# A change to a kernel

A Trainium2 kernel in raw Bass. Each change is traced through the code before it is run; then its result is given, and at the end why.

## The inputs

From the reference program:

~~~python
D_MODEL = 1024
BATCH = 1
SEQ = 512
DEPTH = 2
N_MIXERS = 2
PLE_DIM = 256
ATT_HEADS = 16
ATT_HEAD_DIM = 64
ATT_WIDTH = ATT_HEADS * ATT_HEAD_DIM
QUERY_BLOCK = 128
REC_HEADS = 8
REC_KEY_DIM = 128
REC_VAL_DIM = 128
REC_WIDTH = REC_HEADS * REC_KEY_DIM
REC_VWIDTH = REC_HEADS * REC_VAL_DIM
CHUNK = 64
N_ATT_LAYERS = (DEPTH + 1) // 2
N_REC_LAYERS = DEPTH // 2
EPS = 1e-6
DEPTH_2 = 1
HEAD_DIM = 64
N_HEADS_A = 8
N_HEADS_B = 8
WIDTH_A = N_HEADS_A * HEAD_DIM
WIDTH_B = N_HEADS_B * HEAD_DIM
ROPE_DIM = HEAD_DIM // 4
ROPE_THETA = 500000.0
IDX_HEADS = 8
IDX_DIM = 64
TOPK_MAX = 256
BLOCK_Q = 128
D_FF = 4 * D_MODEL
IN_SPLITS = (WIDTH_A, WIDTH_A, WIDTH_A,
             WIDTH_B, WIDTH_B, WIDTH_B,
             IDX_HEADS * IDX_DIM, IDX_DIM,
             IDX_HEADS,
             D_MODEL, D_MODEL)
IN_COLS = sum(IN_SPLITS)
_drawn_inputs = setup_inputs
def setup_inputs(seed=0):
    out = dict(first_inputs(seed))
    for name, value in second_inputs(seed + 1).items():
        if name != "x":
            out[name + "_2"] = value
    return out
def setup_inputs(seed=0):
    import zlib
    import numpy as np
    out = dict(_drawn_inputs(seed))
    spreads = {}
    factors = {'b_ada_2': 4.807, 'g_post_mix_2': 3.677, 'g_pre_ffn_2': 3.712, 'g_post_ffn_2': 3.82}
    for name, (base, spread) in spreads.items():
        noise = np.random.default_rng([zlib.crc32(name.encode()), seed]).standard_normal(out[name].shape)
        drawn = base * np.exp(spread * noise) if base else spread * noise
        out[name] = __import__('jax').numpy.asarray(drawn.astype(out[name].dtype))
    for name, factor in factors.items():
        out[name] = (out[name] * factor).astype(out[name].dtype)
    return out
~~~

## The kernel

This version passes the check below. Parts that the changes do not touch are left out, as marked.

~~~python
from contextlib import ExitStack
import numpy as np
import concourse.bass as bass
from concourse import mybir
P = 128
T = 512
TT = T // P
D = 1024
KT = D // P
G = 512
HD = 64
NEG = -3.0e38
EPS = 1e-6
TOPK = min(256, T // 4)
# ... lines 15 to 20 stand in the diff
KOFF = [0, 128, 384, 768]
SPREAD = {4: [(), (0, 1, 2), (3, 4, 5), (6, 7)], 2: [(0, 1, 2), (3, 4, 5, 6, 7)]}
F32 = mybir.dt.float32
F32R = mybir.dt.float32r
I32 = mybir.dt.int32
ALU = mybir.AluOpType
ACT = mybir.ActivationFunctionType
AX = mybir.AxisListType
TV = "DDDDADDADDAA"
TV_T, TV_V = (0, 2, 5, 8), (4, 7, 10, 11)
MID = "AAAADDDDAAAADDDD"
MID_T = (4, 6, 12, 14)
def out_stages(l, extra):
    return [(f"outa{l}", "DDDD", 2, 0, 0), (f"pt{l}", "DD", 0, 0, 0), *extra, (f"outb{l}", "DDDD", 2, 0, 0),
            (f"mid{l}", MID, 2, 0, 0), (f"pg{l}", "A" * 8, 4, 8, 0)]
STAGES = [
    ("tv0", "AAAA", 2, 0, 0), ("v0", "AAAA", 2, 0, 0), ("fl0", "A", 0, 0, 0), ("q0", "A" * 8, 4, 0, 0), ("ka0", "AAAA", 2, 0, 0),
    ("ada_r", "A", 0, 0, 0), ("kb0", "AAAA", 2, 0, 0), ("ada_c", "A", 0, 0, 0), ("g0", "", 4, 0, 0),
    *out_stages(0, []),
    ("tv1", TV, 2, 0, 0), ("v1", "AAAA", 2, 0, 0), ("fq1", "A" * 16, 8, 8, 0), ("ada_l", "D", 0, 0, 0), ("g1", "", 4, 0, 0),
    *out_stages(1, [("modt", "A", 0, 0, 0)]),
    ("tv2", TV, 2, 0, 0), ("qi2", "AAAAAAADDDAA", 2, 4, 0), ("vb2", "AAAAAAA" * 4, 2, 0, 0), ("qka2", "A" * 16, 4, 8, 0),
    ("b2", "A" * 8, 4, 0, 0), ("ga2", "", 4, 0, 0), ("gb2", "", 4, 0, 0), ("merge2", "A" * 16, 4, 16, 8),
    ("outa2", "DDDD", 2, 0, 0), ("outb2", "DDDD", 2, 0, 0), ("norm3", "D" * 8 + "AAAA", 2, 4, 4),
    ("ffn", "AAAADDDDDDDD" * 7 + "D" * 8, 30, 28, 28),
]
BASE, WHO, _at = {}, "", [0, 0, 0, 0]
for _name, _who, *_use in STAGES:
    BASE[_name] = tuple(_at)
    WHO += _who
    _at = [a + b for a, b in zip(_at, [len(_who), *_use])]
CHUNKS = _at[1]
SLOTS = 3
def stk(i, e, u):
    return 6 * i + 2 * (2 - u) + e + 1
class Chain:
    def __init__(self, eng, sem):
        self.eng, self.sem, self.n = eng, sem, 0
    def mark(self, ins):
        self.n += 1
        ins.then_inc(self.sem, 1)
    def wait(self):
        self.eng.wait_ge(self.sem, self.n)
    def after(self, ins):
        self.mark(ins)
        self.wait()
def build(nc, a):
    ctx = ExitStack()
    with ctx:
        def sb(name, shape, dt=F32):
            return ctx.enter_context(nc.sbuf_tensor(name, shape, dt))
        def sem(name):
            return ctx.enter_context(nc.semaphore(name))
        h = sb("h", [P, TT, D])
        slots_at = nc.sbuf_base
        slots = sb("slots", [P, 4 * 4096])
        at = {x: slots_at + 4 * 4096 * j for j, x in enumerate("ABCD")}
        slot = {x: slots[:, 4096 * j:4096 * j + 4096] for j, x in enumerate("ABCD")}
        feat = {x: slot[x][:, :].rearrange("p (k t) -> p k t", k=KT) for x in "ABCD"}
# ... lines 80 to 85 left out
        wk = nc.alloc_sbuf_tensor_at("work_hi", [P, KT, T], F32, offset=y_at)
        wl = nc.alloc_sbuf_tensor_at("work_lo", [P, KT, T], F32, offset=yl_at)
        raw, wh, wlo = [], [], []
        for s in range(SLOTS):
            raw_at = nc.sbuf_base
            raw.append(sb(f"w_raw{s}", [P, 4, G]))
            wlo.append(nc.alloc_sbuf_tensor_at(f"w_lo{s}", [P, 4, G], F32R, offset=raw_at))
            wh.append(sb(f"w_hi{s}", [P, 4, G], F32R))
        beside_h = [x[:, :, :].rearrange("p a (b c) -> p (a b) c", b=2) for x in wh]
        beside_l = [x[:, :, :].rearrange("p a (b c) -> p (a b) c", b=2) for x in wlo]
        beside_r = [x[:, :, :].rearrange("p a (b c) -> p (a b) c", b=2) for x in raw]
        ev_at = nc.sbuf_base
        ev = sb("ev", [P, 4, T])
        grow_at = nc.sbuf_base
        grow = sb("gain_row", [P, D])
        mask_at = nc.sbuf_base
        mask = sb("causal_mask", [P, T])
        stick = nc.alloc_sbuf_tensor_at("stick_sums", [P, 2 * P], F32R, offset=grow_at)
        grow_r = nc.alloc_sbuf_tensor_at("stick_hi0", [P, G], F32R, offset=grow_at + 4 * G)
        ev_r = nc.alloc_sbuf_tensor_at("stick_hi1", [P, 2, T], F32R, offset=ev_at + 8 * T)
        mask_r = nc.alloc_sbuf_tensor_at("stick_hi2", [P, T], F32R, offset=mask_at)
        stick_lo = nc.alloc_sbuf_tensor_at("stick_lo", [P, 6, T], F32R, offset=at["A"])
        ident = sb("ident", [P, P])
        small = sb("small_columns", [P, P + KT])
        gain0 = small[:, P:P + KT]
        modc, c_col = small[:, 0:48], small[:, 48:56]
        g_mix, g_post_mix, g_ffn, g_post_ffn = (small[:, 56 + 8 * j:64 + 8 * j] for j in range(4))
        lb_in = small[:, 88:104].rearrange("p (l k) -> p l k", l=2)
        ocol, bfc, sel, eps = small[:, 104:105], small[:, 105:106], small[:, 106:122], small[:, 122:123]
        mods = nc.dram_tensor("mod_rows", (6, D), F32)
        lbc = sb("lb_cols", [P, 6, KT])
        stat = sb("stat", [P, 64])
        stat2 = sb("stat2", [P, 32])
        sel_neg = sb("head_select_neg", [P, 16], F32R)
        m8 = sb("max8", [P, 8])
        one_in_32 = sb("one_in_32", [P, 34])
        perm = slot["D"][:, 3072:3200]
        rope = [slot["D"][:, 2048:2560], slot["D"][:, 2560:3072]]
        dup, perm_dup = slot["D"][:, 3200:3328], slot["D"][:, 3328:3456]
        wki = slot["B"][:, 2 * D:3 * D].rearrange("p (k n) -> p k n", k=KT)
        wki_h = nc.alloc_sbuf_tensor_at("w_ki_hi", [P, KT, P], F32R, offset=at["B"] + 12288)
        wki_l = nc.alloc_sbuf_tensor_at("w_ki_lo", [P, KT, P], F32R, offset=at["B"] + 8192)
        ki_raw = feat["A"][:, 7, :]
        idx_r = [feat["B"][:, j, :] for j in range(4)]
        x_cols = feat["D"]
        ada_w = [wk[:, 0:4, :], wk[:, 4:8, :], wl[:, 0:4, :]]
        ada_acc = [wl[:, j, :] for j in range(4, 8)] + [ev[:, j, :] for j in range(4)] + [wl[:, j, :] for j in range(4, 8)]
        ada_rows = ada_acc[0]
        msum = ev[:, 0, 0:48]
        tok_p = slot["C"][:, 0:1024].rearrange("p (t d) -> p t d", t=TT)
        junk = [slot["C"][:, 2048 + D * j:3072 + D * j] for j in range(2)]
        mod_rows = slot["C"][0:48, 1024:1152]
        p_h = nc.alloc_sbuf_tensor_at("p_hi", [P, 2, T], F32R, offset=at["D"])
        p_l = nc.alloc_sbuf_tensor_at("p_lo", [P, 2, T], F32R, offset=at["D"] + 4096)
        g_row, s_row = slot["B"][:, 0:D], slot["B"][:, D:2 * D]
        g_row3, s_row3 = slot["A"][:, 0:D], slot["A"][:, D:2 * D]
        wfl = slot["B"][:, 3 * D:4 * D].rearrange("p (k n) -> p k n", k=KT)
        wfl_h = nc.alloc_sbuf_tensor_at("w_fl_hi", [P, KT, P], F32R, offset=at["B"] + 4096)
# ... lines 144 to 150 stand in the diff
        stk_lo = [[stick_lo[:, 3 * e + u, :] for u in range(3)] for e in range(2)]
        isc = slot["A"][:, 2048:3328]
        level = ev[:, 0, 0:192].rearrange("p (l s) -> p l s", l=6).bitcast(I32)
        r_sc = [wk[:, 4 + e, :] for e in range(2)]
        def gate1(tile):
            return wk[:, 6 + tile, :] if tile < 2 else feat["A"][:, tile - 2, :]
        r_f2 = wk[:, 0:4, :].rearrange("p a (b c) -> p (a b) c", b=2)
        r_tree = wl[:, 0:4, :].rearrange("p a (b c) -> p (a b) c", b=2)
        r_kt = [wl[:, 4 + e, 0:384] for e in range(2)]
        r_st = [[wl[:, 4 + e, 384:512]] + [wl[:, 6, (2 * e + j) * P:(2 * e + j + 1) * P] for j in range(2)] for e in range(2)]
        r_junk = wl[:, 7, 0:2 * P]
        r_near = [wl[:, 7, (2 + e) * P:(3 + e) * P] for e in range(2)]
        bias_k = nc.alloc_sbuf_tensor_at("bias_k", [P, T], F32R, offset=at["D"] + 2048 * 4)
        fox_s = [[ev[:, e, :], ev[:, 2 + e, :], feat["D"][:, 5 + e, :]] for e in range(2)]
        fox_p = [[feat["D"][:, 2 * j + e, :] for j in range(2)] for e in range(2)]
        top_s = [[ev[:, e, :], ev[:, 2 + e, :], wl[:, 4 + e, :]] for e in range(2)]
        top_p = [[wk[:, 4 + 2 * j + e, :] for j in range(2)] for e in range(2)]
        nmax, esum, rsum = stat[:, 16:24], stat[:, 48:56], stat[:, 56:64]
        ps = ctx.enter_context(nc.psum_tensor("banks", [P, 8, 512], F32))
        w_landed = [sem(f"w_landed{s}") for s in range(SLOTS)]
        w_split, w_ready, w_free = sem("w_split"), sem("w_ready"), sem("w_free")
        bank_full, free = sem("bank_full"), {"A": sem("free_act"), "D": sem("free_dve")}
        ev_free, hi_done = sem("ev_free"), sem("hi_done")
        const_in, late_in = sem("const_in"), sem("late_in")
        dve_self, act_self = sem("dve_self"), sem("act_self")
        stored = sem("stored")
        S = {}
        def sg(name):
            if name not in S:
                S[name] = sem(name)
            return S[name]
        def emptied(n):
            return free[WHO[n]], WHO[:n + 1].count(WHO[n])
        def cols(w, c0, n=G, k0=0, kn=4):
            return w[k0 * P:(k0 + kn) * P, c0:c0 + n].rearrange("(k p) n -> p k n", p=P)
        win0, wout0 = a["att_w_in"][0], a["att_w_out"][0]
        win1, wout1 = a["rec_w_in"][0], a["rec_w_out"][0]
        win2, wout2 = a["w_in_2"][0], a["w_out_2"][0]
        wada = a["w_ada_2"][0]
        wff1, wff2 = a["w_ff1_2"][0], a["w_ff2_2"][0]
        def rows_of_chunk(c):
            return 2 if c in [BASE[f"mid{l}"][1] + n for l in range(2) for n in range(2)] else 4
        ctx.enter_context(nc.allow_non_contiguous_dma(reason="small columns of gains"))
        block = ctx.enter_context(nc.Block())
        @block.sync
        def _(sp):
            count = [0]
            def slot_of():
                c = count[0]
                if c >= SLOTS:
                    sp.wait_ge(w_free, c - SLOTS + 1)
                count[0] += 1
                return c % SLOTS
            def load(src, kn=4):
                s = slot_of()
                sp.dma_start(raw[s][:, 0:kn, :], src).then_inc(w_landed[s], 16)
            def load_groups(w, n, c0=0):
# ... lines 208 to 222 left out
            first = [2 * D, 2 * D + G, 0, G, D, D + G]
            for j in range(4):
# ... lines 225 to 227 left out
                sp.dma_start(raw[s][:, 2 * (j % 2):2 * (j % 2) + 2, :], cols(win0, first[0], k0=2 * j, kn=2))\
# ... lines 229 to 231 left out
            for adas in (0, 0, 3, 0, 0, 4, 3, 3, 3, 0):
# ... lines 233 to 235 left out
                load(cols(win0, first[count[0] // 2], k0=4 * (count[0] % 2)))
# ... lines 237 to 275 left out
        @block.gpsimd
# ... lines 277 to 288 left out
        @block.tensor
        def _(pe):
# ... lines 291 to 394 left out
            def attention(x, pairs, bias, side, probs, turned, q_of, k_of, v_of):
                steps, per = 4 * pairs, pairs // 2
                for t in range(steps + 3):
                    if t < steps:
                        i, q = divmod(t, 4)
# ... lines 400 to 422 left out
                    if t >= 3:
                        b = t - 3
                        i, q = divmod(b, 4)
# ... lines 426 to 547 left out
            for i in range(4):
                q_, k_ = [feat["A"][:, 2 * i + e, :] for e in range(2)], [feat["C"][:, 2 * i + e, :] for e in range(2)]
                for s in range(8):
                    for e in range(2):
# ... lines 552 to 565 left out
                        for unit in [u] if u < 8 else [] if u == 8 else [u - 1] if u < 15 else []:
                            beside("g1", 2 * i + unit // 8, unit % 8)
# ... lines 568 to 578 left out
                for unit in (14, 15):
                    beside("g1", 2 * i + unit // 8, unit % 8)
# ... lines 581 to 606 left out
            def rope_group(n, c):
                group(n, c, True)
                for m in range(4):
                    permuted(n + 4 + m, n + m, perm, ev[:, m, :])
# ... lines 611 to 620 left out
            permuted(n + 5, n, perm, ev[:, 0, :])
            permuted(n + 6, n + 1, perm, ev[:, 1, :])
# ... lines 623 to 628 left out
            permuted(n + 10, n + 2, perm, ev[:, 2, :])
            permuted(n + 11, n + 3, perm, ev[:, 3, :])
            n, c, _, _ = BASE["vb2"]
            for m in range(TT):
                wait_bank(n)
                for ch in range(2):
                    if m == 0:
                        pe.wait_ge(w_ready, c + (ch - 1))
                    for k in range(4):
                        mm = three(bank(n), (c + ch) % SLOTS, k, xh, xl, 4 * ch + k, m, False, ch == 0 and k == 0, ch == 1 and k == 3)
                    if ch == 0 and m == TT - 1:
                        mm.then_inc(w_free, 1)
                mm.then_inc(bank_full, 1)
                if m == TT - 1:
                    pe.drain().then_inc(w_free, 1)
                pe.wait_ge(sg("ki_ready"), 1)
                pe.wait_ge(ev_free, BASE["qi2"][2] + 5 + m)
                for q in range(1, TT):
                    kw = (q + 1) * P
                    for e in range(2):
                        wait_bank(n + 2 * q + e - 1)
                    for e in range(2):
                        hs = slice(HD * e, HD * e + HD)
                        pe.matmul(bank(n + 2 * q + e - 1)[:, 0:kw], feat["A"][hs, m, q * P:q * P + P], ki_raw[hs, 0:kw],
                                  start=True, stop=True).then_inc(bank_full, 1)
                n += 7
            n0, c0, u0, _ = BASE["qka2"]
            for g in range(2):
                rope_group(n0 + 8 * g, c0 + 2 * g)
            n0, c0, _, _ = BASE["b2"]
            for g in range(2):
                group(n0 + 4 * g, c0 + 2 * g, True)
            all_banks_free("merge2")
            attention("top", 4, False, "ga2", top_s, top_p, lambda i: feat["B"][:, i, :], lambda i: feat["B"][:, 4 + i, :],
                      lambda j, hd: tok["C"][:, j, HD * hd:HD * hd + HD])
            def unit_bank(e, j, t0):
                u, o = STK_UNIT[j]
                return ps[:, 3 * e + u, o + (t0 - j) * P:o + (TT - j) * P]
            def stick_scores(i, j, stop):
                qs, ks = feat["D"][:, i, :], feat["D"][:, 4 + i, :]
                for e in range(2):
                    hs = slice(HD * e, HD * e + HD)
                    mm = pe.matmul(unit_bank(e, j, j), ks[hs, j * P:j * P + P], qs[hs, j * P:T], start=True, stop=stop)
                    if stop and j < 3:
                        mm.then_inc(sg("stk_z"), 1)
            def stick_first(i, u):
                if i > 0:
                    pe.wait_ge(sg("stk_att"), stk(i - 1, 1, u))
                for j in [j for j in reversed(range(TT)) if STK_UNIT[j][0] == u]:
                    stick_scores(i, j, True)
            def stick_sums(i, j):
                pe.wait_ge(sg("stk_sp"), stk(i, 1, STK_UNIT[j][0]))
                stick_scores(i, j, False)
                for e in range(2):
                    for j2 in range(j, TT):
                        u, o = STK_UNIT[j2]
                        cut = slice(o, o + (TT - j2) * P)
                        pe.matmul(unit_bank(e, j, j2), tri if j2 == j else ones, stk_hi[e][u][:, cut], start=False, stop=False)
# ... lines 687 to 711 stand in the diff
                    for e in range(2):
                        hs, v0 = slice(HD * e, HD * e + HD), G + i * P + HD * e
                        u, o = STK_UNIT[j]
                        pe.wait_ge(sg("stk_att"), stk(i, e, u))
# ... lines 716 to 723 stand in the diff
            for g in range(4):
                group(n0 + 4 * g, c0 + g, True, act_h=yh, act_l=yl, a0=4 * (g % 2), chunks=1)
            groups("outa2", 1, False, ready=(sg("merged"), 0))
            group_by_halves(BASE["outb2"][0], BASE["outb2"][1], xh, xl)
            n0, c, _, _ = BASE["norm3"]
            for t in range(2):
                turn(n0 + 2 * t, t, tok["D"], (sg("norm3_xn"), t + 1))
            def half_of(half, m, ch):
                cut, s, w = slice(2 * half * P, 2 * half * P + 2 * P), (c + ch) % SLOTS, slice(m * P, m * P + P)
                out = bank(n0 + 8 + m)[:, cut]
                for k in range(4):
                    pe.matmul(out, wh[s][:, k, w], xh[:, 4 * ch + k, cut], start=ch == 0 and k == 0, stop=False)
                    pe.matmul(out, wh[s][:, k, w], xl[:, 4 * ch + k, cut], start=False, stop=False)
                    mm = pe.matmul(out, wlo[s][:, k, w], xh[:, 4 * ch + k, cut], start=False, stop=ch == 1 and k == 3)
                return mm
            pe.wait_ge(*emptied(n0 + 3))
            for ch in range(2):
                pe.wait_ge(w_ready, c + (ch - 1))
                for m in range(4):
                    half_of(0, m, ch)
                turn(n0 + 4 + 2 * ch, 2 + ch, tok["D"], (sg("norm3_xn"), ch + 3))
            pe.wait_ge(*emptied(n0 + 7))
            for m in range(4):
                half_of(1, m, 0)
                half_of(1, m, 1).then_inc(bank_full, 1)
            for ch in range(2):
                pe.drain().then_inc(w_free, 1)
            n, c, _, _ = BASE["ffn"]
            u0 = BASE["norm3"][2]
            for i in range(1, 9):
                if i < 8:
                    group(n, c, True)
                    n, c = n + 4, c + 2
                if i > 0:
                    pe.wait_ge(ev_free, u0 + 4 * i + 4)
                    for g in range(2):
                        group(n + 4 * g, c + g, False, act_h=yh, act_l=yl, a0=4 * ((i - 1) % 2), chunks=1)
                    n, c = n + 8, c + 2
        @block.scalar
        def _(act):
            A = Chain(act, act_self)
            highs = [0]
            def high(c):
                assert c == highs[0], (c, highs[0])
                highs[0] += 1
                s = c % SLOTS
                act.wait_ge(w_landed[s], 16 * (c // SLOTS + 1))
                kn = rows_of_chunk(c)
                act.activation(wh[s][:, 0:kn, :], raw[s][:, 0:kn, :], ACT.Copy).then_inc(w_split, 1)
            def high_after(name, d=0):
                high(BASE[name][1] + d + 2)
            def empty(n, dst, func=ACT.Copy, **kw):
                act.wait_ge(bank_full, n + 1)
                act.activation(dst, ps[:, n % 8, :], func, **kw).then_inc(free["A"], 1)
            def empty_to_ev(n, u, func=ACT.Copy, **kw):
                act.wait_ge(ev_free, u + 1)
                empty(n, ev[:, u % 4, :], func, **kw)
            squares = []
            def square(name, src, total, to=None):
# ... lines 783 to 787 left out
                squares.append((sg(name + "_squared"), 1 + sum(x[0] is sg(name + "_squared") for x in squares)))
# ... lines 789 to 823 left out
            def out_and_ple(l):
# ... lines 825 to 872 left out
                def square_of_half(m):
                    half, t = divmod(m, 4)
# ... lines 875 to 923 left out
                g, th = feat["A"][:, tile, :], feat["B"][:, tile, :]
# ... lines 925 to 991 left out
            act.dma_start(ev[:, 0, 0:192], a["c_levels"]).then_inc(sg("level_in"), 16)
# ... lines 993 to 1042 left out
            def rope_group(name, g, dst, scale):
                n, u = BASE[name][0] + 8 * g, BASE[name][2] + 4 * g
                high_after(name, 2 * g)
                for m in range(4):
                    empty_to_ev(n + m, u + m, scale=scale)
                high_after(name, 2 * g + 1)
                for m in range(4):
                    empty(n + 4 + m, dst(m))
            n, _, u, _ = BASE["qi2"]
            high_after("qi2", 0)
            for m in range(4):
                empty_to_ev(n + m, u + m)
            empty(n + 4, ki_raw)
            high_after("qi2", 1)
            for m, b in enumerate((5, 6, 10, 11)):
                empty(n + b, feat["A"][:, m, :])
            n = BASE["vb2"][0]
            for m in range(TT):
                empty(n + 7 * m, tok["C"][:, m, G:D])
                if m == 1:
                    high_after("vb2", 0)
                for j in range(6):
                    b = 6 * m + j
                    if b >= 4:
                        act.wait_ge(sg("idx_acc"), b - 3)
                    act.wait_ge(bank_full, n + 7 * m + j + 2)
                    kw = (j // 2 + 2) * P
                    act.activation(idx_r[b % 4][:, 0:kw], ps[:, (n + 7 * m + j + 1) % 8, 0:kw], ACT.Relu).then_inc(free["A"], 1)
            high_after("vb2", 1)
            act.wait_ge(sg("idx_acc"), 24)
            rope_group("qka2", 0, lambda m: feat["B"][:, m, :], HD ** -0.5)
            rope_group("qka2", 1, lambda m: feat["B"][:, 4 + m, :], 1.0)
            empty_groups("b2", 1, lambda m: feat["D"][:, m, :], scale=HD ** -0.5)
            act.wait_ge(ev_free, BASE["qka2"][2] + 12)
            empty_groups("b2", 1, lambda m: feat["D"][:, 4 + m, :], skip=4)
            act.dma_start(grow[:, 0:512], a["c_stick"]).then_inc(sg("tri_in"), 16)
            act.sem_inc(sg("ga2_free"), 1)
            attention("top", 4, "ga2", top_s, top_p, lambda tile: beside(
                "ga2", tile, feat["A"][:, tile, :] if tile < 2 else feat["B"][:, GATE_A[tile], :]))
            for k in range(KT):
                src = feat["A"][:, GATE_A.index(k), :] if GATE_A.index(k) < 2 else feat["B"][:, k, :]
                act.activation(feat["B"][:, k, :], src, ACT.Sigmoid).then_inc(sg("gates"), 1)
            act.wait_ge(sg("gates"), KT)
            act.preload_act_table_set("natural_log_exp_and_others")
            def stick_logs(i, u):
                w = STK_COLS[u]
                for e in range(2):
                    act.wait_ge(sg("stk_z"), stk(i, e, u))
                    act.activation(stk_sp[e][u][:, 0:w], ps[:, 3 * e + u, 0:w], ACT.Abs).then_inc(sg("stk_abs"), 1)
                for e in range(2):
                    act.wait_ge(sg("stk_abs"), stk(i, e, u))
                    act.activation(stk_sp[e][u][:, 0:w], stk_sp[e][u][:, 0:w], ACT.Exp, scale=-1.0).then_inc(sg("stk_exp"), 1)
                for e in range(2):
                    act.wait_ge(sg("stk_exp"), stk(i, e, u))
                    act.activation(stk_sp[e][u][:, 0:w], stk_sp[e][u][:, 0:w], ACT.Ln, bias=1.0).then_inc(sg("stk_ln"), 1)
            def stick_weights(i, u):
                w = STK_COLS[u]
# ... lines 1100 to 1112 stand in the diff
                for m in range(4):
                    if g % 2:
                        x = feat["D"][:, GATE_B[4 * (g // 2) + m], :]
                        act.activation(x, x, ACT.Sigmoid).then_inc(sg("gates"), 1)
                    empty_to_ev(n0 + 4 * g + m, u0 + 4 * g + m)
                high_after("merge2", g)
            act.wait_ge(sg("stk_out"), 4)
            act.dma_start(grow[:, :], mods.ap()[2].partition_broadcast(P)).then_inc(sg("gain_row_in"), 16)
            act.dma_start(g_row3, mods.ap()[4].partition_broadcast(P)).then_inc(sg("g_row3"), 16)
            act.dma_start(s_row3, mods.ap()[3].partition_broadcast(P)).then_inc(sg("s_row3"), 16)
            act.preload_act_table_set("sqrt_and_others")
            high_after("outa2", 0)
            for m in range(TT):
                square_of_bank("outa2", BASE["outa2"][0] + m, stat[:, m:m + 1])
                if m == 1:
                    high_after("outa2", 1)
            add_eps("outa2", stat[:, 0:4])
            high_after("outb2", 0)
            def square_of_row(t):
                act.wait_ge(sg("post2"), t + 1)
                square("norm3", h[:, t, :], stat[:, 8 + t:9 + t])
                root("norm3", stat[:, 32 + t:33 + t], stat[:, 8 + t:9 + t], eps)
            n0 = BASE["norm3"][0]
            act.wait_ge(sg("outa2_eps"), 1)
            for half in range(2):
                for m in (2 * half, 2 * half + 1):
                    square_of_bank("outb2", BASE["outb2"][0] + m, stat[:, 4 + m:5 + m])
                    root("outb2", stat[:, 12 + m:13 + m], stat[:, 4 + m:5 + m], stat[:, m:m + 1])
                if half == 0:
                    square_of_row(0)
                    square_of_row(1)
            turned("norm3", n0, 0)
            turned("norm3", n0 + 2, 1)
            high_after("outb2", 1)
            square_of_row(2)
            square_of_row(3)
            turned("norm3", n0 + 4, 2)
            turned("norm3", n0 + 6, 3)
            act.wait_ge(sg("post2"), TT)
            act.dma_start(grow[:, :], mods.ap()[5].partition_broadcast(P)).then_inc(sg("gain_row_in"), 16)
            n, c, u, _ = BASE["norm3"]
            high(c + 2)
            for m in range(4):
                empty_to_ev(n + 8 + m, u + m, ACT.Relu)
            high(c + 3)
            n, c, u, _ = BASE["ffn"]
            for i in range(1, 9):
                if i < 8:
                    high(c + 2)
                    for m in range(4):
                        empty_to_ev(n + m, u + m, ACT.Relu)
                    high(c + 3)
                    n, c, u = n + 4, c + 2, u + 4
                if 0 < i < 8:
                    high(c + 2)
                    high(c + 3)
                    n, c = n + 8, c + 2
            for m in range(8):
                half, t = divmod(m, 4)
# ... lines 1172 to 1179 left out
        @block.vector
        def _(dve):
# ... lines 1182 to 1232 left out
            def out_and_ple(l):
# ... lines 1234 to 1237 left out
                    dve.tensor_tensor(p_l[:, k, :], ps[:, (n + k) % 8, :], p_h[:, k, :].bitcast(F32), ALU.subtract).then_inc(free["D"], 1)
# ... lines 1239 to 1245 left out
                def add_gated(m):
                    half, t = divmod(m, 4)
                    dve.wait_ge(*emptied(n0 + m))
                    e = ev[:, (u0 + m) % 4, :]
                    hh = h[:, t, half * G:half * G + G]
                    V.after(dve.tensor_tensor(e, e, tok["A"][:, t, half * G:half * G + G], ALU.mult))
# ... lines 1252 to 1321 left out
            def modulation(first, last):
                for n in range(first, last):
# ... lines 1324 to 1337 left out
            def modulation_columns(first, last, sums):
                V.after(dve.tensor_tensor(modc[:, first:last], modc[:, first:last], sums, ALU.add))
# ... lines 1340 to 1409 left out
            for m in range(8):
                dve.wait_ge(*emptied(n0 + m))
                e = ev[:, (u0 + m) % 4, :]
# ... lines 1413 to 1428 left out
            dve.sem_inc(free["D"], 1)
# ... lines 1430 to 1500 left out
            def rope_tile(n, u, dst):
                dve.wait_ge(*emptied(n))
                e = ev[:, u % 4, :]
# ... lines 1504 to 1514 left out
            dve.sem_inc(free["D"], 3)
# ... lines 1516 to 1521 left out
                    strip = isc[:, KOFF[q]:KOFF[q] + kw]
                    dve.wait_ge(*emptied(BASE["vb2"][0] + 7 * m + j + 1))
                    V.after(dve.scalar_tensor_tensor(out=strip, in0=idx_r[b % 4][:, 0:kw],
                                                     scalar=stat2[:, 8 * q + hh:8 * q + hh + 1],
                                                     in1=mask[:, 384 - q * P:512] if hh == 0 else strip,
                                                     op0=ALU.mult, op1=ALU.add))
                    dve.sem_inc(sg("idx_acc"), 1)
            for m, b in enumerate((5, 6, 10, 11)):
                rope_tile(n + b, u + m, feat["A"][:, m, :])
                if m > 0:
                    index_sums(m - 1)
            index_sums(3)
            tw, eq = slot["A"][:, 0:512], slot["A"][:, 512:1024]
            def choose(q):
                kw = (q + 1) * P
                strip, w, e = isc[:, KOFF[q]:KOFF[q] + kw], tw[:, 0:kw], eq[:, 0:kw]
                V.after(dve.tensor_copy(w, strip))
                for r in range(TOPK // 8):
                    V.after(dve.max(m8[:, :], w))
                    if r < TOPK // 8 - 1:
                        V.after(dve.match_replace(w, m8[:, :], w, NEG))
                V.after(dve.tensor_scalar(e, strip, m8[:, 7:8], None, ALU.is_equal))
                V.after(dve.tensor_scalar(w, strip, m8[:, 7:8], None, ALU.is_gt))
                V.after(dve.tensor_reduce(stat[:, 24:25], w, AX.X, ALU.add))
                V.after(dve.tensor_scalar(stat[:, 25:26], stat[:, 24:25], -1.0, float(TOPK), ALU.mult, ALU.add))
                V.after(dve.tensor_tensor_scan(strip, e, e, 0.0, ALU.add, ALU.bypass))
                V.after(dve.scalar_tensor_tensor(out=e, in0=strip, scalar=stat[:, 25:26], in1=e, op0=ALU.is_le, op1=ALU.mult))
                V.after(dve.tensor_tensor(w, w, e, ALU.add))
                V.after(dve.tensor_scalar(strip, w, 1.0, -NEG, ALU.subtract, ALU.mult))
            V.after(dve.tensor_copy(isc[:, 0:P], mask[:, 384:512]))
            choose(1)
            n, _, u, _ = BASE["qka2"]
            for m in range(4):
                rope_tile(n + 4 + m, u + m, feat["B"][:, m, :])
            choose(2)
            for m in range(4):
                rope_tile(n + 12 + m, u + 4 + m, feat["B"][:, 4 + m, :])
            choose(3)
            dve.wait_ge(*emptied(BASE["merge2"][0] - 1))
            dve.wait_ge(sg("tri_in"), 16)
            V.after(dve.tensor_copy(stick[:, :], grow[:, 0:2 * P]))
            dve.sem_inc(sg("tri_ready"), 1)
            attention("top", 4, lambda q: isc[:, KOFF[q]:KOFF[q] + (q + 1) * P], top_s, output_of_top)
            dve.sem_inc(sg("gb2_free"), 1)
            def diagonals(x, u):
                return x[:, 0:384].rearrange("p (a c) -> p a c", c=P)[:, 0:3:2, :] if u == 2 else x[:, 0:P].unsqueeze(1)
            def each(mask_, u):
                return mask_.unsqueeze(1).broadcast_to([P, 2 if u == 2 else 1, P])
            def stick_masks(i, u):
                for e in range(2):
                    dve.wait_ge(sg("stk_r"), stk(i, e, u))
                    x = diagonals(ps[:, 3 * e + u, :], u)
                    dve.tensor_tensor(x, x, each(strict_neg, u), ALU.add).then_inc(sg("stk_arg"), 1)
            def stick_split(i, e, u):
                w = STK_COLS[u]
                x, hi, lo = stk_sp[e][u][:, 0:w], stk_hi[e][u][:, 0:w], stk_lo[e][u][:, 0:w]
                dve.wait_ge(sg("stk_ln"), stk(i, e, u))
                V.after(dve.scalar_tensor_tensor(out=x, in0=ps[:, 3 * e + u, 0:w], scalar=0.0, in1=x, op0=ALU.max, op1=ALU.add))
# ... lines 1580 to 1604 stand in the diff
                    k = 4 * (g // 2) + m
                    dve.wait_ge(*emptied(n0 + 4 * g + m))
                    dve.wait_ge(sg("gates"), KT + (k + 1 if g % 2 else 4 * (g // 2)))
                    e, ya = ev[:, (u0 + 4 * g + m) % 4, :], feat["B"][:, GATE_A[k], :]
                    if g % 2 == 0:
                        V.after(dve.tensor_tensor(ya, e, ya, ALU.mult))
                    else:
                        V.after(dve.tensor_tensor(e, e, feat["D"][:, GATE_B[k], :], ALU.mult))
                        V.after(dve.tensor_tensor(e, ya, e, ALU.add))
                        split_tile(e, s0 + k, X, k).then_inc(sg("merged"), 1)
                        dve.wait_ge(sg("merged"), k + 1)
                    dve.sem_inc(ev_free, 1)
            first_half(2)
            n = BASE["norm3"][0]
            second_half(2, 0)
            second_half(2, 1)
            dve.wait_ge(sg("g_row3"), 16)
            dve.wait_ge(sg("s_row3"), 16)
            whole_rows("norm3", 0, g_row3, s_row3)
            whole_rows("norm3", 1, g_row3, s_row3)
            second_half(2, 2)
            gain_of_second_half(2, 3)
            lows("norm3", n, 0)
            lows("norm3", n + 2, 1)
            new_rows(2, 3)
            whole_rows("norm3", 2, g_row3, s_row3)
            whole_rows("norm3", 3, g_row3, s_row3)
            lows("norm3", n + 4, 2)
            lows("norm3", n + 6, 3)
            def squared_relu(n, u, s, i):
                for m in range(4):
                    dve.wait_ge(*emptied(n + m))
                    e = ev[:, (u + m) % 4, :]
                    V.after(dve.tensor_tensor(e, e, e, ALU.mult))
                    split_tile(e, s + m, Y, 4 * (i % 2) + m).then_inc(ev_free, 1)
            squared_relu(n + 8, BASE["norm3"][2], BASE["norm3"][3], 0)
            n, _, u, s = BASE["ffn"]
            for i in range(1, 9):
                if i < 8:
                    squared_relu(n, u, s, i)
                    n, u, s = n + 4, u + 4, s + 4
                if i > 0:
                    for m in range(8 if i < 8 else 4):
                        y = tok["B"][:, m % 4, (m // 4) * G:(m // 4) * G + G]
                        dve.wait_ge(bank_full, n + m + 1)
                        if i == 1:
                            dve.tensor_copy(y, ps[:, (n + m) % 8, :]).then_inc(free["D"], 1)
                        else:
                            dve.wait_ge(*emptied(n + m - (12 if i < 8 else 8)))
                            dve.tensor_tensor(y, y, ps[:, (n + m) % 8, :], ALU.add).then_inc(free["D"], 1)
                    n += 8
            n -= 8
            dve.wait_ge(sg("gain_row_in"), 64)
            for t in range(TT):
                dve.wait_ge(*emptied(n + t))
                V.after(dve.tensor_tensor(tok["D"][:, t, 0:G], tok["B"][:, t, 0:G], grow[:, 0:G], ALU.mult))
            for t in range(TT):
                m = 4 + t
                y = tok["B"][:, t, G:D]
                dve.wait_ge(bank_full, n + m + 1)
                dve.tensor_tensor(y, y, ps[:, (n + m) % 8, :], ALU.add).then_inc(free["D"], 1)
                dve.wait_ge(*emptied(n + m))
                V.mark(dve.tensor_tensor(tok["D"][:, t, G:D], y, grow[:, G:D], ALU.mult))
                dve.wait_ge(sg("post3_root"), t + 1)
                V.after(dve.reciprocal(stat[:, 12 + t:13 + t], stat[:, 12 + t:13 + t]))
                dve.scalar_tensor_tensor(out=h[:, t, :], in0=tok["D"][:, t, :], scalar=stat[:, 12 + t:13 + t], in1=h[:, t, :],
                                         op0=ALU.mult, op1=ALU.add).then_inc(sg("final"), 1)
# ... lines 1672 to 1731 left out
~~~

## The check

Each version is built for the chip and then run in the instruction-level simulator with its race detector on. The run must end, and the outputs must be finite and agree with the reference within bounds. A version can fail by a data race, a semaphore race, a deadlock, NaN or inf, wrong values, a read of memory that it has not written, or a refusal by the build. The simulator fills memory that was never written with NaN and refuses most reads of bytes that still belong to an earlier tile.

## Change 1, to the kernel above

~~~diff
--- before.py
+++ after.py
@@ -15,6 +15,7 @@
 ISCALE = (64 ** -0.5) * (8 ** -0.5)
 STK_UNIT = [(0, 0), (1, 0), (2, 0), (2, 256)]
 STK_COLS = [512, 384, 384]
+STK_DENSE = [(6, 2, 0, 1, 4, 3), (0, 3, 3, 2, 4, 4), (0, 3, 3, 2, 4, 4), (0, 3, 3, 2, 4, 4)]
 GATE_A = [3, 7, 0, 4, 1, 5, 2, 6]
 GATE_B = [3, 7, 0, 4, 1, 5, 2, 6]
 TREE = {4: 0, 8: 128, 16: 192, 32: 224, 64: 240, 128: 248}
@@ -144,7 +145,7 @@
         wfl_l = nc.alloc_sbuf_tensor_at("w_fl_lo", [P, KT, P], F32R, offset=at["B"] + 8192)
         tri, ones = stick[:, 0:P], stick[:, P:2 * P]
         strict, strict_neg = grow[:, 2 * P:3 * P], grow[:, 3 * P:4 * P]
-        stk_sp = [[feat["A"][:, 3 * e + u, :] for u in range(3)] for e in range(2)]
+        stk_sp = [[feat["A"][:, 3 * e, :], feat["A"][:, 3 * e + 1, :], (wk, wl)[e][:, 6, :]] for e in range(2)]
         stk_at = [[feat["A"][:, 6, :], feat["A"][:, 7, :], slot["C"][:, 0:G]],
                   [slot["C"][:, j * D:j * D + G] for j in (1, 2, 3)]]
         stk_hi = [[ev_r[:, 0, :], ev_r[:, 1, :], mask_r[:, :]], [grow_r[:, :], yh[:, 7, :], yl[:, 7, :]]]
@@ -687,25 +688,11 @@
                         mm = pe.matmul(unit_bank(e, j, j2), tri if j2 == j else ones, stk_lo[e][u][:, cut], start=False, stop=j2 == TT - 1)
                     if j < 3:
                         mm.then_inc(sg("stk_r"), 1)
-            def stick_beside(i, units):
-                for unit in units:
+            def stick_beside(i, block):
+                first = sum(STK_DENSE[i][:block])
+                for unit in range(first, first + STK_DENSE[i][block]):
                     beside("gb2", 2 * i + unit // 8, unit % 8)
-            pe.wait_ge(sg("tri_ready"), 1)
-            for u in (2, 1, 0):
-                stick_first(0, u)
-            for i in range(4):
-                stick_beside(i, range(0, 10))
-                stick_sums(i, 3)
-                stick_sums(i, 2)
-                stick_beside(i, range(10, 11))
-                stick_sums(i, 1)
-                stick_beside(i, range(11, 12))
-                stick_sums(i, 0)
-                stick_beside(i, range(12, 14))
-                if i < 3:
-                    stick_first(i + 1, 2)
-                    stick_first(i + 1, 1)
-                stick_beside(i, range(14, 16))
+            def stick_output(i):
                 if i > 0:
                     pe.wait_ge(sg("stk_out"), i)
                 for j in range(TT):
@@ -716,8 +703,27 @@
                         mm = pe.matmul(ps[hs, 6, j * P:T], tok["C"][:, j, v0:v0 + HD], stk_at[e][u][:, o:o + (TT - j) * P],
                                        start=j == 0, stop=j == TT - 1)
                 mm.then_inc(sg("stk_o"), 1)
+            pe.wait_ge(sg("tri_ready"), 1)
+            for u in (2, 1, 0):
+                stick_first(0, u)
+            for i in range(4):
+                stick_beside(i, 0)
+                stick_sums(i, 3)
+                stick_sums(i, 2)
+                stick_beside(i, 1)
+                stick_sums(i, 1)
+                stick_beside(i, 2)
+                if i < 3:
+                    stick_first(i + 1, 2)
+                stick_beside(i, 3)
+                stick_sums(i, 0)
+                if i < 3:
+                    stick_first(i + 1, 1)
+                stick_beside(i, 4)
+                stick_output(i)
                 if i < 3:
                     stick_first(i + 1, 0)
+                stick_beside(i, 5)
             pe.wait_ge(sg("stk_out"), 4)
             pe.wait_ge(sg("gb2_free"), 9)
             n0, c0, _, _ = BASE["merge2"]
@@ -1100,13 +1106,19 @@
                 for e in range(2):
                     act.wait_ge(sg("stk_arg"), stk(i, e, u))
                     act.activation(stk_at[e][u][:, 0:w], ps[:, 3 * e + u, 0:w], ACT.Exp).then_inc(sg("stk_att"), 1)
+            for u in (2, 1, 0):
+                stick_logs(0, u)
             for i in range(4):
-                stick_logs(i, 2)
-                stick_logs(i, 1)
-                stick_logs(i, 0)
-                for u in (2, 1, 0):
-                    stick_weights(i, u)
+                stick_weights(i, 2)
+                stick_weights(i, 1)
+                if i < 3:
+                    stick_logs(i + 1, 2)
+                stick_weights(i, 0)
+                if i < 3:
+                    stick_logs(i + 1, 1)
                 high_after("gb2", i)
+                if i < 3:
+                    stick_logs(i + 1, 0)
             act.wait_ge(sg("gb2_moved"), 2)
             n0, _, u0, _ = BASE["merge2"]
             for g in range(4):
@@ -1580,25 +1592,34 @@
                 V.after(dve.tensor_tensor(diagonals(x, u), diagonals(x, u), each(strict, u), ALU.mult))
                 V.after(dve.tensor_copy(hi, x))
                 dve.tensor_tensor(lo, x, hi.bitcast(F32), ALU.subtract).then_inc(sg("stk_sp"), 1)
+            def gate_moved(tile):
+                i, second = divmod(tile, 2)
+                dve.wait_ge(sg("gb2_full"), tile + 1)
+                dve.tensor_copy(ev[:, second, :] if i == 0 else feat["D"][:, i - 1 + 4 * second, :], ps[:, 7, :]).then_inc(sg("gb2_free"), 1)
+            for u in (2, 1):
+                for e in range(2):
+                    stick_split(0, e, u)
             for i in range(4):
-                stick_split(i, 0, 2)
-                dve.wait_ge(sg("gb2_full"), 2 * i + 1)
-                dve.tensor_copy(ev[:, 0, :] if i == 0 else feat["D"][:, i - 1, :], ps[:, 7, :]).then_inc(sg("gb2_free"), 1)
-                stick_split(i, 1, 2)
-                for u in (1, 0):
-                    for e in range(2):
-                        stick_split(i, e, u)
-                    stick_masks(i, u + 1)
+                stick_split(i, 0, 0)
+                gate_moved(2 * i - 1 if i else 0)
+                stick_masks(i, 2)
+                stick_split(i, 1, 0)
+                stick_masks(i, 1)
+                if i > 0:
+                    gate_moved(2 * i)
                 stick_masks(i, 0)
-                dve.wait_ge(sg("gb2_full"), 2 * i + 2)
-                dve.tensor_copy(ev[:, 1, :] if i == 0 else feat["D"][:, i + 3, :], ps[:, 7, :]).then_inc(sg("gb2_free"), 1)
-                if i == 3:
+                if i < 3:
+                    for u in (2, 1):
+                        for e in range(2):
+                            stick_split(i + 1, e, u)
+                else:
                     for j in range(2):
                         dve.tensor_copy(feat["D"][:, 3 + 4 * j, :], ev[:, j, :]).then_inc(sg("gb2_moved"), 1)
                 dve.wait_ge(sg("stk_o"), i + 1)
                 V.after(dve.tensor_copy(yh[:, i + 4, :], ps[:, 6, :]))
                 dve.tensor_tensor(yl[:, i + 4, :], ps[:, 6, :], yh[:, i + 4, :].bitcast(F32), ALU.subtract)\
                    .then_inc(sg("stk_out"), 1)
+            gate_moved(7)
             n0, _, u0, s0 = BASE["merge2"]
             for g in range(4):
                 for m in range(4):
~~~

### Trace

1. The hunks, in order.
 - `STK_DENSE`: four rows of six unit counts.
 - `stk_sp[e][2]` moves from A tiles 2 and 5 to `wk[:,6,:]` and `wl[:,6,:]`.
 - PE: `stick_beside` takes a block number, `stick_output` is split out, and `stick_first(i+1,·)` is issued earlier. Banks 0 to 7; `stk_z`, `stk_r`, `stk_o`, `gb2_full`, `gb2_free`.
 - ACT: the logs of pair i+1 are interleaved with the weights of pair i. `stk_abs/exp/ln/att`; `high_after("gb2", i)` comes before the last logs.
 - DVE: `gate_moved(tile)`, splits one pair ahead, masks moved, tile 7 moved after the loop. `stk_sp`, `stk_arg`, `gb2_free`, `gb2_moved`.

2. Unit counts. Row 0 sums 6+2+0+1+4+3=16; the others sum 0+3+3+2+4+4=16. So each pair issues units 0..15 in order, tiles 2i and 2i+1. For pair 0, tile 0 fills in block 1 and unit 8 is in block 3. For later pairs tile 2i fills in block 3 and unit 8 is in block 4.

3. Semaphore numbering. `stk` gives 6i+1,2 for u=2, 6i+3,4 for u=1 and 6i+5,6 for u=0. Each producer must keep the order 2,1,0 within a pair.
 - PE firsts: (1,2),(1,1),(1,0).
 - ACT: each of logs and weights keeps 2,1,0.
 - DVE: splits (i+1,·,2),(i+1,·,1), then (i+1,0,0),(i+1,1,0); masks 2,1,0.
 Each semaphore still has one producing engine and a monotone meaning.

4. Does early `stick_logs(i+1,u)` overwrite lows that PE still reads? `stick_lo` lies at `at["A"]`, so `stk_lo[e][u]` is A tile 3e+u, which was also `stk_sp[e][u]`. `sums(i,0)` reads the lows of all three units. `first(i+1,2)` comes before `sums(i,0)`, so logs(i+1,2) may run during it, but they now write `wk`/`wl` tile 6. Logs (i+1,1) wait on `stk_z` from `first(i+1,1)`, issued after `sums(i,0)`; the Trainium skill's TensorE page states that matmuls start and complete in program order. Logs (i+1,0) come later still. The alias is closed.

5. Who else owns tile 6 of `wk`/`wl`? These sit at `y_at`/`yl_at`; the yh/yl declarations are left out, but they are taken as the same storage. Before: `top_p` includes `wk[:,6,:]`, passed as `turned` and consumed by PE before `stick_first(0,2)`, whose `stk_z` gates ACT's first write. `top_s` uses `wl` 4 and 5 only. After: the output writes `yh[:, i+4, :]`, tile 6 at i=2. DVE in iteration 2 first runs `stick_split(3, e, 2)`, the last reader of tile 6, then the u=1 splits with their `V.after` waits, then waits `stk_o` 3, then writes tile 6. Logs (3,2) precede that through `stk_ln`. No logs follow for u=2. `stk_hi` uses tile 7, not 6. This closes.

6. Can `stick_split(i+1,e,u)` overwrite hi or lo while `sums(i,·)` reads? The early splits follow `stick_masks(i,0)`, which waits `stk_r` up to 6i+6, incremented by the final matmul of `sums(i,0)`. Every sum of pair i is finished. Closed.

7. Are `stk_at` tiles rewritten before `stick_output(i)` reads them? `stick_weights(i+1,2)` waits `stk_arg` 6i+7, marked by DVE in iteration i+1, after DVE waited `stk_o` i+1. Closed. Bank 6: PE waits `stk_out` i before output i.

8. PSUM banks 3e+u. `first(i+1,u)` waits `stk_att` stk(i,1,u), reached after DVE masks and ACT Exp for both e. `sums(i,j)` waits `stk_sp` of its unit's e=1, so both splits have read the bank, and logs preceded them. `split` waits `stk_ln`, after Abs read the bank. No two engines meet in one.

9. Deadlock, pair 0. PE: 6 units, sums 3 and 2 (`stk_sp` 2, from the DVE prologue), units 6,7 set `gb2_full` 1, sums 1 (`stk_sp` 4, prologue). `first(1,2)` needs `stk_att` 2. DVE: split(0,0,0) needs only prologue logs, `gate_moved(0)` needs full 1, then masks(0,2): available. ACT weights(0,2) follows. Unit 8 needs free 2, from `gate_moved(0)`. `sums(0,0)` needs sp 6, from split(0,1,0), after masks(0,2). ACT weights(0,1), then logs(1,2) with z already issued, then weights(0,0) after masks(0,0). `first(1,1)` needs att 4. Output 0 needs att 6. Splits (1,·,1) need logs(1,1), whose z precedes block 4. No cycle.

10. Pair 1. Block 1's unit 0 of tile 2 needs free 3, from `gate_moved(1)`, after split(1,0,0). That needs logs(1,0), whose z comes from `first(1,0)`, issued before block 5 of pair 0; full 2 comes from that block. `gate_moved(2)` needs full 3 from block 3, before which PE waits att 8, from weights(1,2) after masks(1,2), earlier on DVE. Block 4 needs free 4, from `gate_moved(2)`, after masks(1,1), fed by `sums(1,1)`, already issued. Pair 3 is the same with tiles 5 and 6; `stick_output(3)` waits `stk_out` 3, from DVE iteration 2; tile 7 fills in block 5 and `gate_moved(7)` takes free to 9, met by PE's `gb2_free` 9.

11. Weights ring. `high_after("gb2", i)` touches chunk c+i+2, whose slot belonged to c+i-1. Its units end in block 5 of pair i-1, which depends on no later ACT instruction beyond logs and weights of pair i-1 and `gate_moved`. At i=1 ACT may wait there, after weights(1,0), with pair 0's units long issued. The body of `beside` is left out; its order of tiles and units is unchanged.

12. Gate destinations. Tiles 0,1 go to `ev` 0,1 (`ev_r` starts 8·512=4096 bytes in, at tile 2). Tile 2i goes to D[i-1], tile 2i+1 to D[i+3], as before: each belonged to q or k of pair i-1, whose scores are done. Tile 7 goes to D[6], after the loop.

13. `gb2_moved` now fires before tile 7 is moved. Can ACT apply Sigmoid to D[6] too early? D[6] is `GATE_B[7]`, used at g=3. ACT's g=0 `empty_to_ev` first waits `bank_full` of merge2, and PE issues merge2 only after `gb2_free` 9. ACT is therefore ordered after the move. Copies of `ev` 0,1 into D[3], D[7] follow masks(3,0), so pair 3's scores are finished, and ACT writes `ev` after `gb2_moved` 2.

14. Operands: `gate_moved` copies PSUM to SBUF fp32 on VectorE, legal; no new space is taken. The riskiest access is `stk_sp[e][2]` in tile 6 against `yh[:,6,:]`/`yl[:,6,:]`, closed by DVE's order, splits of pair 3 before the i=2 output. The reordering computes the same values. The forecast is a pass, with a small remainder for the left-out `beside` and attention bodies.

Verdict before the run: it passes the check (chance of passing: 86 in 100).

### Result

The version passed the check. It also gave the right result on a Trainium2 chip.

## Why change 1 passed

A near version failed with a data race:

~~~text
RaceCondition: Single-core race (core 0)
WRITE(slots) without proper synchronization with prior op READ(stick_lo_58) which is PE instruction #5240, but this WRITE is only synchronized with PE instructions through #5228.
Prior Instruction I-7140 :  PE Matmult out=[dt.float32@banks_set+256:[[4096, 128], [1, 256]]] in=[dt.float32r@stick_lo_58_set+1024:[[3072, 128], [1, 256]], dt.float32r@stick_sums_54_set+128:[[256, 128], [1, 128]]] start_tensor_calc=False stop_tensor_calc=False tile_size=(128, 128) tile_position=(0, 0) 
[cut]
~~~

From that version to this one:

~~~diff
--- before.py
+++ after.py
@@ -146,5 +146,5 @@
         tri, ones = stick[:, 0:P], stick[:, P:2 * P]
         strict, strict_neg = grow[:, 2 * P:3 * P], grow[:, 3 * P:4 * P]
-        stk_sp = [[feat["A"][:, 3 * e + u, :] for u in range(3)] for e in range(2)]
+        stk_sp = [[feat["A"][:, 3 * e, :], feat["A"][:, 3 * e + 1, :], (wk, wl)[e][:, 6, :]] for e in range(2)]
         stk_at = [[feat["A"][:, 6, :], feat["A"][:, 7, :], slot["C"][:, 0:G]],
                   [slot["C"][:, j * D:j * D + G] for j in (1, 2, 3)]]
~~~

The riskiest move is issuing `stick_first(i + 1, 2)` before `stick_sums(i, 0)`. It lets `stick_logs(i + 1, 2)` start, since ACT waits there only on `stk_z`. `stick_sums(i, 0)` still reads the lows of every unit, and `stick_lo` sits at `at["A"]`, where row 3e+u is the same bytes as the old `stk_sp[e][u]`.

The line `(wk, wl)[e][:, 6, :]` takes the u=2 scratch off those rows.

The near version kept the old line. Its message names a PE read of `stick_lo` at offset 1024, 256 wide, into `banks` at 256, with the second half of `stick_sums`. That is e=0, unit 2, j=0, j2=2 of `stick_sums(i, 0)`. The write to `slots` is synchronized only through #5228, before read #5240. The writer is likely ACT's Abs in `stick_logs(i + 1, 2)`; the printed message does not name it.

In the kernel before the change, ACT ran those logs after `stick_weights(i, 0)`, and PE issued the first scores after `stick_sums(i, 0)`. The deciding rule comes from the code's aliases and the message: a write by one engine needs a wait that covers another engine's last read of the same bytes. Units 1 and 0 keep their rows because their first scores are issued after `stick_sums(i, 0)`.

The trace in hindsight. The forecast was right. Step 4 decided it: it named the alias, the early scores and the moved scratch, which is the near version's race. Step 5 covered the new home, tile 6, up to the i=2 output. The sums of `STK_DENSE`, the `stk` values, `gb2_free` reaching 9 and `GATE_B[7]` = 6 all recount correctly. Step 5 rested on the left-out `yh`/`yl` declarations and on the attention body; steps 9 to 11 rested on the left-out body of `beside`. The pass settles the doubts about order and deadlock for the simulator, and the separate chip run gave the right result.

To carry over. When a software pipeline issues the next round's first matmuls before the current round's last ones, list every buffer that their semaphore lets another engine write, and compare its byte range, aliases included, with what the remaining matmuls still read.
